# A change to a kernel

A Trainium2 kernel in Tile for eight cores. Each change is traced through the code before it is run; then its result is given, and at the end why.

## The inputs

From the reference program:

~~~python
D_MODEL = 2048
BATCH = 1
SEQ = 256
DEPTH = 2
DEC_BATCH = 1
DEC_SEQ = 512
PAST_LEN = 128
HEAD_DIM = 64
N_HEADS_TOTAL = D_MODEL // HEAD_DIM
H_C = N_HEADS_TOTAL // 4
H_A = (N_HEADS_TOTAL - H_C) // 2
H_B = N_HEADS_TOTAL - H_C - H_A
KV_A = H_A // 4
KV_B = H_B // 4
KV_C = H_C // 4
C_PATTERNS = ((128, 1), (512, 4), (2048, 16))
N_C_GROUPS = len(C_PATTERNS)
D_MIX = (H_A + H_B + H_C) * HEAD_DIM
BLOCK = 128
WIN_A = 128
GRID_W = 64
ROPE_THETA = 10000.0
T5_BUCKETS = 32
T5_MAX_DISTANCE = 1024
N_BIAS_HEADS = H_A + N_C_GROUPS * H_C
RMS_EPS = 1e-6
NEG_INF = -1e30
SPLIT_SIZES = (
    H_A * HEAD_DIM, KV_A * HEAD_DIM, KV_A * HEAD_DIM, H_A * HEAD_DIM,
    H_B * HEAD_DIM, KV_B * HEAD_DIM, KV_B * HEAD_DIM, H_B * HEAD_DIM,
    N_C_GROUPS * H_C * HEAD_DIM, N_C_GROUPS * KV_C * HEAD_DIM, N_C_GROUPS * KV_C * HEAD_DIM, H_C * HEAD_DIM,
)
D_IN_PROJ = sum(SPLIT_SIZES)
kernel_name = "hybrid_parallel_group_encoder"
_drawn_inputs = setup_float32
def setup_float32(seed: int = 0) -> dict:
    key = jax.random.key(0)
    ks = jax.random.split(key, 13)
    f32 = jnp.float32
    return {
        "x_prompt": jax.random.normal(ks[0], (BATCH, SEQ, D_MODEL), f32),
        "x_sample": jax.random.normal(ks[1], (DEC_BATCH, DEC_SEQ, D_MODEL), f32),
        "ln_g": 1.0 + 0.05 * jax.random.normal(ks[2], (DEPTH, D_MODEL), f32),
        "w_in": jax.random.normal(ks[3], (DEPTH, D_MODEL, D_IN_PROJ), f32) * D_MODEL ** -0.5,
        "q_norm_a": 1.0 + 0.05 * jax.random.normal(ks[4], (DEPTH, HEAD_DIM), f32),
        "k_norm_a": 1.0 + 0.05 * jax.random.normal(ks[5], (DEPTH, HEAD_DIM), f32),
        "sink_a": 0.5 * jax.random.normal(ks[6], (DEPTH, H_A), f32),
        "q_norm_b": 1.0 + 0.05 * jax.random.normal(ks[7], (DEPTH, HEAD_DIM), f32),
        "k_norm_b": 1.0 + 0.05 * jax.random.normal(ks[8], (DEPTH, HEAD_DIM), f32),
        "q_norm_c": 1.0 + 0.05 * jax.random.normal(ks[9], (DEPTH, HEAD_DIM), f32),
        "k_norm_c": 1.0 + 0.05 * jax.random.normal(ks[10], (DEPTH, HEAD_DIM), f32),
        "rel_bias": 0.1 * jax.random.normal(ks[11], (T5_BUCKETS, N_BIAS_HEADS), f32),
        "w_out": jax.random.normal(ks[12], (DEPTH, D_MIX, D_MODEL), f32) * D_MIX ** -0.5,
    }
def setup_float32(seed=0):
    import zlib
    import numpy as np
    out = dict(_drawn_inputs(seed))
    spreads = {}
    factors = {'ln_g': 6.004,
     'q_norm_a': 8.0,
     'k_norm_a': 8.0,
     'sink_a': 8.0,
     'q_norm_b': 8.0,
     'k_norm_b': 8.0,
     'q_norm_c': 8.0,
     'k_norm_c': 8.0,
     'rel_bias': 8.0}
    for name, (base, spread) in spreads.items():
        noise = np.random.default_rng([zlib.crc32(name.encode()), seed]).standard_normal(out[name].shape)
        drawn = base * np.exp(spread * noise) if base else spread * noise
        out[name] = jnp.asarray(drawn.astype(out[name].dtype))
    for name, factor in factors.items():
        out[name] = (out[name] * factor).astype(out[name].dtype)
    return out
def setup_inputs():
    return {k: jnp.asarray(v).astype(jnp.bfloat16) for k, v in setup_float32(0).items()}
~~~

## The kernel

This version passes the check below. Parts that the changes do not touch are left out, as marked.

~~~python
import contextlib
import math
import numpy as np
import ml_dtypes
import concourse.bass as bass
from concourse import mybir
dt = mybir.dt
ALU = mybir.AluOpType
ACTF = mybir.ActivationFunctionType
AX = mybir.AxisListType
F32, F32R, F16, BF = dt.float32, dt.float32r, dt.float16, dt.bfloat16
ALL = [list(range(8))]
EPS = 1e-6
NEG = -1e30
TOK = 768
NCH = 16
S_U2 = 1.0 / 64.0
# ... lines 18 to 22 left out
def _bucket(rel):
    half, me = 16, 8
# ... lines 25 to 89 left out
def kernel(tc, ins, outs):
# ... lines 91 to 95 left out
    rem = within(pid - hi * 4, 0, 3)
    jj = within(pid // 2 - hi * 2, 0, 1)
    cj = pid // 6
    half = within(pid - (pid // 2) * 2, 0, 1)
# ... lines 100 to 102 left out
    SB = tc.tile_pool(name="sb", bufs=1)
    UP = tc.tile_pool(name="up", bufs=1)
    ST = tc.tile_pool(name="st", bufs=1)
    WK = tc.tile_pool(name="wk", bufs=2)
    PB = tc.tile_pool(name="pb", bufs=5, space=bass.MemoryType.PSUM)
    PX = tc.tile_pool(name="px", bufs=3, space=bass.MemoryType.PSUM)
    DR = tc.tile_pool(name="dr", bufs=1, space=bass.MemoryType.DRAM)
    with SB as sb, UP as up, WK as wk, PB as pb, PX as px, DR as dr, contextlib.ExitStack() as es_:
# ... lines 111 to 114 left out
        id16 = sb.tile([128, 128], F16, name="id16", tag="id16")
# ... lines 116 to 134 left out
        with nc.allow_non_contiguous_dma(reason="small"):
# ... lines 136 to 158 left out
        for c in range(4):
            for k in range(4):
                kt = c * 4 + k
                ps = px.tile([128, TOK], BF, name="pst", tag="aux")
# ... lines 163 to 179 left out
        gln = sb.tile([2, 6, 256], BF, name="gln", tag="rb")
        nc.gpsimd.memset(gln[:], -NEG)
        pl = px.tile([4, 7 * NW], F32, name="pl", tag="aux")
        nc.tensor.matmul(pl[:], rbf[:, 0:4], oh[:], start=True, stop=True)
        nc.vector.tensor_copy(out=ln[:, :, 127 - WT:128 + WT], in_=pl[:].rearrange("p (d t) -> p d t", t=NW))
        pl2 = px.tile([2, 385], F32, name="pl2", tag="aux")
# ... lines 186 to 188 left out
        LD = dr.tile([4 * 1792 + 1536 + 512], BF, name="lines", tag="lines")
        w_in, w_out = ins["w_in"], ins["w_out"]
        def load_w(l, hook=None):
# ... lines 192 to 196 left out
            qo = ab_base + 192 * rem
            qc = [3840 + 512 * g + 64 * pid for g in range(3)]
            pieces = [
                [(0, ko[0], 64), (64, ko[1], 64)],
                [(0, ko[2], 64), (64, vo[2], 64)],
                [(0, vo[0], 64), (64, vo[1], 64)],
                [(0, qo, 64), (64, qc[0], 64)],
                [(0, qo + 64, 64), (64, qc[1], 64)],
                [(0, qo + 128, 64), (64, qc[2], 64)],
# ... lines 206 to 219 stand in the diff
            nc.sync.dma_start(out=wo[:, :, 0, :], in_=ab[0:128])
            nc.sync.dma_start(out=wo[0:64, :, 1, :], in_=ab[128:192])
# ... lines 222 to 228 stand in the diff
            def win(o, P, D, J):
                v = LD[o:o + D * 256].rearrange("(o d j) -> o d j", o=1, j=256)[:, :, 0:J]
                a = list(list(x) for x in v.ap)
                return bass.AP(v.tensor, v.offset, [[1, P]] + a[1:])
            tab = sb.tile([128, 28, 128], BF, name="tab", tag="tab")
            nc.sync.dma_start(out=tab[:], in_=win(0, 128, 28, 128))
            tp = sb.tile([128, 28, 64], BF, name="tabp", tag="tabp")
            tg = sb.tile([128, 4, 128], BF, name="tg", tag="tg")
            nc.sync.dma_start(out=tg[:], in_=win(7168 + 256, 128, 4, 128))
            tgp = sb.tile([128, 5, 64], BF, name="tgp", tag="tgp")
# ... lines 239 to 244 left out
        bones = sb.tile([128, 128], F32R, name="bones", tag="bones")
        nc.vector.tensor_copy(out=bones[:], in_=bo32[:])
        ones32 = sb.tile([128, 128], F32, name="ones32", tag="ones32")
        nc.vector.memset(ones32[:], 1.0)
        onesr = sb.tile([128, 128], F32R, name="onesr", tag="onesr")
        nc.vector.tensor_copy(out=onesr[:], in_=ones32[:])
        ones_s = sb.tile([128, 128], F32R, name="ones_s", tag="ones_s")
        nc.vector.tensor_scalar(out=ones_s[:], in0=ones32[:], scalar1=1.0 / (16 * 2048), scalar2=None, op0=ALU.mult)
        pn = px.tile([128, 14], BF, name="pn", tag="aux")
        nc.tensor.transpose(pn[:], nt[:], idb[0:14, 0:14])
        nvf = sb.tile([128, 14], F32, name="nvf", tag="nvf")
        nc.vector.tensor_copy(out=nvf[:], in_=pn[:])
# ... lines 257 to 264 stand in the diff
                    nc.vector.tensor_scalar(out=s3[:], in0=s2[:], scalar1=-1.0, scalar2=None, op0=ALU.mult)
                    sinks.append((s2, s3))
            gl2f = sb.tile([128, 2], F32, name="gl2f", tag="gl2f")
            nc.vector.tensor_scalar(out=gl2f[:], in0=nvf[:, 12:14], scalar1=S_U2, scalar2=None, op0=ALU.mult)
            return gl2f
        sinks = []
        SWAP = [(i + 16) % 32 for i in range(32)]
        qgain, kgain = [], []
        for l in range(2):
            nv = {n: nvf[:, 2 * i + l:2 * i + l + 1] for i, n in enumerate(("ka", "kb", "kc", "qa", "qb", "qc"))}
            ga = sb.tile([128, 2], F32, name=f"qg{l}", tag=f"qg{l}")
            t1 = wk.tile([128, 2], F32, name="t1", tag="tiny")
            nc.vector.tensor_scalar(out=t1[0:64, 0:1], in0=nv["qa"][0:64], scalar1=flags[0:64, 0:1], scalar2=-0.125, op0=ALU.mult, op1=ALU.mult)
            nc.vector.tensor_scalar(out=t1[0:64, 1:2], in0=nv["qb"][0:64], scalar1=flags[0:64, 1:2], scalar2=-0.125, op0=ALU.mult, op1=ALU.mult)
            nc.vector.tensor_tensor(out=ga[0:64, 0:1], in0=t1[0:64, 0:1], in1=t1[0:64, 1:2], op=ALU.add)
            nc.vector.tensor_scalar(out=ga[64:128, 0:1], in0=nv["qc"][64:128], scalar1=-0.125, scalar2=None, op0=ALU.mult)
            nc.vector.stream_shuffle(out=ga[:, 1:2], in_=ga[:, 0:1], mask=SWAP)
            qgain.append(ga)
            ka = sb.tile([128, 2], F32, name=f"kg{l}", tag=f"kg{l}")
            t3 = wk.tile([128, 3], F32, name="t3", tag="tiny3")
            for i, n in enumerate(("ka", "kb", "kc")):
                nc.vector.tensor_scalar(out=t3[:, i:i + 1], in0=nv[n], scalar1=flags[:, 3 + i:4 + i], scalar2=None, op0=ALU.mult)
            nc.vector.reduce_sum(out=ka[:, 0:1], in_=t3[:], axis=AX.X)
            nc.vector.stream_shuffle(out=ka[:, 1:2], in_=ka[:, 0:1], mask=SWAP)
            kgain.append(ka)
        kty = within(jj - cj, 0, 1)
        def rope_load(l):
            out = []
            for nm, N, gains in (("k", 384, kgain[l]), ("q", TOK, qgain[l])):
                for cs, g in (("cos", 0), ("sin", 1)):
                    P = 64 if nm == "q" else 128
# ... lines 296 to 301 left out
                    src = cst[cs][bass.ds(kty, 1), :, bass.ds(half * 384, 384)] if nm == "k" else cst[cs][bass.ds(hi, 1), 0:64, :]
                    nc.scalar.dma_start(out=b[:P, :N], in_=src.rearrange("o p t -> (o p) t"))
                    out.append((t, b, P, N, gains[:, g:g + 1]))
            return out
        def rope_scale(l, loaded, which):
            for t, b, P, N, g in loaded[2 * which:2 * which + 2]:
                nc.scalar.activation(out=t[:P, 0:N], in_=b[:P, :N], func=ACTF.Copy, scale=g[:P, :])
        rts0 = rope_load(0)
        def stats(pss, s):
            eb = sb.tile([1, TOK], F32R, name="epsb", tag="epsb")
            epb = sb.tile([128, 1], F32, name="epb", tag="epb")
            nc.vector.memset(epb[:], EPS * s * s)
            rb = sb.tile([128, TOK], F32, name="rb", tag="rb")
            for ps, a, b in pss:
                nc.vector.tensor_scalar(out=eb[:, a:b], in0=ps[0:1, :b - a], scalar1=EPS, scalar2=EPS * s * s, op0=ALU.add, op1=ALU.mult)
                nc.scalar.activation(out=rb[:, a:b], in_=ps[:, :b - a], func=ACTF.Ln, scale=s * s, bias=epb[:])
            nc.scalar.activation(out=rb[:], in_=rb[:], func=ACTF.Exp, scale=-0.5)
            return eb, rb
        def stats0():
            ms = sb.tile([128, 6], F32, name="ms", tag="ms")
            nc.vector.reduce_sum(out=ms[:], in_=ms4[:], axis=AX.X)
            dg = wk.tile([128, 6, 128], F32R, name="dg", tag="sqr")
            for b in range(6):
                nc.vector.tensor_scalar(out=dg[:, b, :], in0=id32[:], scalar1=ms[:, b:b + 1], scalar2=1.0 / 2048, op0=ALU.mult, op1=ALU.mult)
            pss = []
            for a, b in ((0, 256), (256, TOK)):
# ... lines 328 to 334 stand in the diff
        xres = sb.tile([128, 2, TOK], F32, name="xres", tag="xres")
        def load_res():
            xo = wk.tile([128, 6, 256], BF, name="xo", tag="rr")
            cs = bass.ds(pid * 256, 256)
            for b in range(2):
                nc.sync.dma_start(out=xo[b * 64:b * 64 + 64, 0:2, :], in_=XR[0][b][:, :, cs])
            nc.sync.dma_start(out=xo[:, 2:6, :], in_=XR[1][:, :, cs])
            for t in range(2):
                ps = px.tile([128, TOK], BF, name="pst", tag="aux")
# ... lines 344 to 365 stand in the diff
                    nc.tensor.matmul(acc[:, :b - a], lw(kt), u[:, kt, a:b], start=kt == 0, stop=kt == NCH - 1)
# ... lines 367 to 372 stand in the diff
        def rev(ap):
            v = ap.rearrange("p (b c) -> p b c", c=128)
# ... lines 375 to 381 stand in the diff
            r = wk.tile([128, TOK], F32, name="r", tag="rr")
            def ssq(a, b):
                ps = px.tile([128, 512], F32, name="pss", tag="aux")
                nc.tensor.matmul(ps[:, :b - a], bones[:], sq[:, a:b], start=True, stop=False)
                nc.tensor.matmul(ps[:, :b - a], onesr[0:1, :], ebrow(a, b), start=False, stop=True)
                nc.scalar.activation(out=r[:, a:b], in_=ps[:, :b - a], func=ACTF.Ln)
            pend = None
            for piece in pieces:
                if pend is not None:
                    ssq(*pend)
                    pend = None
                if piece is not None:
                    ps, a, b = piece
                    nc.scalar.activation(out=sq[:, a:b], in_=ps, func=ACTF.Square)
# ... lines 396 to 421 stand in the diff
        def layer(l, u, weights, get_stats, rts):
            wts, wo = weights
            hsl = bass.ds(half * 384, 384)
# ... lines 425 to 468 stand in the diff
                    yield
                gc = wk.tile([128, TOK], F16, name="gc", tag="w768")
                nc.vector.tensor_scalar(out=gc[:], in0=gr[:], scalar1=-40.0, scalar2=None, op0=ALU.max)
                yield
                ge = wk.tile([128, TOK], F32, name="ge", tag="rr")
                nc.scalar.activation(out=ge[:], in_=gc[:], func=ACTF.Exp, scale=-1.0)
                nc.scalar.activation(out=ge[:], in_=ge[:], func=ACTF.Ln, bias=1.0)
                gs = wk.tile([128, TOK], F16, name="gs", tag="rr")
                nc.scalar.activation(out=gs[:], in_=ge[:], func=ACTF.Exp, scale=-1.0)
# ... lines 478 to 487 stand in the diff
            KB = ktt[:].bitcast(F32) if l == 0 else ktt[:]
            sdc = hi * 2 + 4
            for i in range(3):
                x64 = within((rem * 3 + i) // 4, 0, 2) * 64
                nc.sync.dma_start(out=KB[0:64, i, :].rearrange("p (h t) -> p h t", h=2), in_=kd[bass.ds(hi * 2, 2), bass.ds(x64, 64), :].rearrange("h r t -> r h t"))
            for h_ in range(2):
                nc.sync.dma_start(out=KB[64:128, :, h_ * 384:h_ * 384 + 384], in_=kd[bass.ds(sdc + h_, 1), :, :].rearrange("o (x r) t -> r (o x) t", x=3))
            for h_ in range(2):
                for i in range(3):
                    x64 = within((rem * 3 + i) // 4, 0, 2) * 64
                    vsrc = vall[:, bass.ds(hi * 2 + h_, 1), :].rearrange("p o (b c) -> p (o b) c", c=192)
                    nc.gpsimd.tensor_copy(out=V[:, h_ * 3:h_ * 3 + 3, i, :], in_=vsrc[:, :, bass.ds(x64, 64)])
                vsrc = vall[:, bass.ds(sdc + h_, 1), :].rearrange("p o (b c d) -> p (o b) c d", c=3, d=64)
# ... lines 501 to 507 stand in the diff
            tab, tabp, tg, tgp = TABS
            class Unit:
                def __init__(self, nq, pw, strips, nkb, vmap, ph, mt, qc0, snk, mix, post=None):
                    self.a = (nq, pw, strips, nkb, vmap, ph, mt, qc0, snk, mix)
                    self.post = post
                def A(self):
                    nq, pw, strips, nkb, vmap, ph, mt, qc0, snk, mix = self.a
                    self.p = wk.tile([128, 1024], F16, name="p", tag="p", bufs=4)
                    self.den = wk.tile([128, 2], F32, name="den", tag="den", bufs=8)
                    self.nm = wk.tile([128, 2], F32, name="nm", tag="nm", bufs=8)
                    self.same = sum(len(x[2]) for x in strips) != nq
                    if self.same:
                        m0 = wk.tile([128, 2], F32, name="m0", tag="m0", bufs=8)
                    exps = []
                    gi = 0
                    for si, (mms, bias, groups) in enumerate(strips):
                        s = pb.tile([128, 512], F32, name="s", tag="sc")
                        for c0, n, qb, i, ks in mms:
                            p0 = (i // 3) * 64
                            nc.tensor.matmul(s[:, c0:c0 + n], qt[i % 3][p0:p0 + 64, qb * 128:qb * 128 + 128], kt[i % 3][p0:p0 + 64, ks:ks + n], start=True, stop=True)
                        for (jq, c0, w, pc), bs in zip(groups, bias):
                            sv = s[:, c0:c0 + w]
                            if len(bs.shape) == 3:
                                sv = sv.rearrange("p (a b) -> p a b", a=bs.shape[1])
                            if self.same:
                                acc = m0[:, 0:1] if si == 0 else self.nm[:, 0:1]
                                init = -NEG if si == 0 else m0[:, 0:1]
                            else:
                                acc = self.nm[:, gi:gi + 1]
                                init = -NEG if snk is None else snk[1]
                            nc.vector.tensor_tensor_reduce(out=sv, in0=bs, in1=sv, scale=1.0, scalar=init, op0=ALU.add, op1=ALU.min, accum_out=acc)
                            exps.append((s, jq, c0, w, pc, gi))
                            gi += 1
                    for s, jq, c0, w, pc, g in exps:
                        nc.scalar.activation(out=self.p[:, pc:pc + w], in_=s[:, c0:c0 + w], func=ACTF.Exp, bias=self.nm[:, jq:jq + 1], scale=-1.0, accum_out=self.den[:, g:g + 1])
                    if snk is not None:
                        self.es = wk.tile([128, 2], F32, name="es", tag="es", bufs=8)
                        nc.scalar.activation(out=self.es[:, 0:nq], in_=self.nm[:, 0:nq], func=ACTF.Exp, bias=snk[0])
                def C(self):
                    nq, pw, strips, nkb, vmap, ph, mt, qc0, snk, mix = self.a
                    den = self.den
                    if snk is not None:
                        nc.vector.tensor_tensor(out=den[:, :nq], in0=den[:, :nq], in1=self.es[:, :nq], op=ALU.add)
                    elif self.same:
                        nc.vector.tensor_tensor(out=den[:, 0:1], in0=den[:, 0:1], in1=den[:, 1:2], op=ALU.add)
                    ri = wk.tile([128, 2], F32, name="ri", tag="ri", bufs=8)
                    nc.vector.reciprocal(out=ri[:, :nq], in_=den[:, :nq])
                    self.dg = wk.tile([128, 2, 128], F16, name="dgh", tag="dgh", bufs=3)
                    for jq in range(nq):
                        nc.vector.tensor_scalar(out=self.dg[:, jq, :], in0=j16[:], scalar1=ri[:, jq:jq + 1], scalar2=None, op0=ALU.mult)
                def D(self):
# ... lines 559 to 561 left out
                    self.pt = wk.tile([128, 6, 256], F16, name="pt", tag="pt", bufs=2)
                    per = 512 // Q
                    for k0 in range(0, nkb, per):
                        kn = min(per, nkb - k0)
                        pp = px.tile([128, 512], F32, name="pp", tag="aux")
                        for k in range(kn):
                            for jq in range(nq):
                                nc.tensor.matmul(pp[:, k * Q + jq * 128:k * Q + jq * 128 + 128], p[:, jq * pw + (k0 + k) * 128:jq * pw + (k0 + k) * 128 + 128], dg[:, jq, :], start=True, stop=True)
# ... lines 570 to 576 stand in the diff
                def E(self):
                    nq, pw, strips, nkb, vmap, ph, mt, qc0, snk, mix = self.a
                    Q = nq * 128
                    y = px.tile([128, 256], F32, name="y", tag="aux")
                    nmm = len(vmap)
                    for m, (k, blk, slot, q0, q1) in enumerate(vmap):
                        nc.tensor.matmul(y[ph:ph + 64, q0:q1], V[:, blk, slot, :], self.pt[:, k, q0:q1], start=m == 0, stop=m == nmm - 1)
                    mc = qc0 - 256 if qc0 >= 256 else qc0
                    nc.vector.scalar_tensor_tensor(out=mix[ph:ph + 64, mt, mc:mc + Q], in0=y[ph:ph + 64, 0:Q], scalar=S_MIX, in1=sg[mt][ph:ph + 64, qc0:qc0 + Q], op0=ALU.mult, op1=ALU.mult)
                    if self.post is not None:
                        self.post()
            def run_units(units, t0, t1, filler):
# ... lines 589 to 602 stand in the diff
            fl = lambda ap: ap.rearrange("p a b -> p (a b)")
            TB = lambda i, r: fl(tab[:, 7 * i + 3 - r:7 * i + 7 - r, :])
            TP = lambda i, b: fl(tabp[:, 7 * i + 2 - 2 * b:7 * i + 6 - 2 * b, :])
            SK = lambda i: (sinks[l][0][:, i:i + 1], sinks[l][1][:, i:i + 1])
# ... lines 607 to 620 left out
            mixS = late.tile([128, 2, 512], F16, name=f"mixS{l}", tag="mixS")
            mixP = late.tile([128, 2, 256], F16, name=f"mixP{l}", tag="mixP")
            if l == 0:
                for b in range(2):
                    t = sb.tile([128, 512], BF, name=f"tpc{b}", tag=f"tpc{b}")
# ... lines 626 to 628 left out
                    TPC.append(t)
            mall = up.tile([128, 8, 2, TOK], F16, name=f"mall{l}", tag=f"mall{l}", offset=0)
            box = []
            cnt = []
            def send(k):
                def f():
                    cc = box[0]
                    out, src = ((mall[:, :, 0, 256:TOK], mixS[:, 0, :]), (mall[:, :, 1, 256:TOK], mixS[:, 1, :]), (mall[:, :, :, 0:256], mixP[:]))[k]
                    pat = "R p t -> S p R t" if k < 2 else "R p a t -> S p R a t"
                    cnt.append(cc.remote_dma_broadcast_einops(out, src, remote_sem=cc.sems[k], repeat=pat))
# ... lines 639 to 648 stand in the diff
            with tc.collective(replica_groups=ALL, shared_outs=[mall[:]], sems=3) as cc:
                box.append(cc)
                units[5].post = send(0)
                run_units(units, 5, len(units) + 3, None)
                cc.wait_inc(cc.sems[0], cnt[0], acquire=[mall[:, :, 0, 256:TOK]])
                cc.wait_inc(cc.sems[1], cnt[1], acquire=[mall[:, :, 1, 256:TOK]])
                cc.wait_inc(cc.sems[2], cnt[2], acquire=[mall[:, :, :, 0:256]])
# ... lines 656 to 658 left out
        rope_scale(1, rts1, 0)
        rope_scale(1, rts1, 1)
        weights1 = load_w(1)
        u2 = up.tile([128, 8, 2, TOK], F16, name="u2", tag="u2", offset=24576)
        pall = wk.tile([128, TOK], F32, name="pall", tag="w768")
        with tc.collective(replica_groups=ALL, shared_outs=[u2[:], pall[:]], sems=2) as cc:
            ns = []
            for pi, (c0, c1, mx_) in enumerate(((256, TOK, "mixS"), (0, 256, "mixP"))):
                N = c1 - c0
                u2l = late.tile([128, 2, N], F16, name=f"u2l{pi}", tag=mx_)
                sqs = []
                for t in range(2):
                    acc = pb.tile([128, 512], F32, name="acc", tag="sc")
                    for k in range(16):
                        nc.tensor.matmul(acc[:, :N], wo[:, k // 2, k % 2, t * 128:(t + 1) * 128], mall[:, k // 2, k % 2, c0:c1], start=k == 0, stop=k == 15)
                    nc.vector.scalar_tensor_tensor(out=xres[:, t, c0:c1], in0=acc[:, :N], scalar=1.0 / S_MIX, in1=xres[:, t, c0:c1], op0=ALU.mult, op1=ALU.add)
                    nc.scalar.activation(out=u2l[:, t, :], in_=xres[:, t, c0:c1], func=ACTF.Copy, scale=gl2f_[0][:, t:t + 1])
                    sq = wk.tile([128, TOK], F32R, name="sq", tag="sqr")
                    nc.gpsimd.tensor_tensor(out=sq[:, :N], in0=xres[:, t, c0:c1], in1=xres[:, t, c0:c1], op=ALU.mult)
                    sqs.append(sq)
                part = wk.tile([16, 512], F32, name="part", tag="rr")
                ps = px.tile([128, 512], F32, name="pss", tag="aux")
                for t in range(2):
                    nc.tensor.matmul(ps[:, :N], onesr[:], sqs[t][:, :N], start=t == 0, stop=t == 1)
                nc.vector.tensor_copy(out=part[:, :N], in_=ps[0:16, :N])
                n = cc.remote_dma_broadcast_einops(u2[:, :, :, c0:c1], u2l[:], remote_sem=cc.sems[pi], repeat="R p a t -> S p R a t")
                n += cc.remote_dma_broadcast_einops(pall[:, c0:c1], part[:, :N], remote_sem=cc.sems[pi], repeat="R p c -> S (R p) c")
                ns.append((n, c0, c1))
            for pi, (n, c0, c1) in enumerate(ns):
                cc.wait_inc(cc.sems[pi], n, acquire=[u2[:, :, :, c0:c1], pall[:, c0:c1]])
        def stats1():
            pallr = wk.tile([128, TOK], F32R, name="pallr", tag="sqr")
            nc.vector.tensor_copy(out=pallr[:], in_=pall[:])
            pss = []
            for a, b in ((256, TOK), (0, 256)):
# ... lines 694 to 700 stand in the diff
        xf = late.tile([128, 6, 256], BF, name="xf", tag="kt")
        with tc.collective(replica_groups=ALL, shared_outs=[oall[:]], sems=6) as cc:
            ns = []
            for b in (2, 3, 4, 5, 0, 1):
                ps = px.tile([128, 256], F32, name="pso", tag="aux")
                for k in range(16):
                    nc.tensor.matmul(ps[:], mall[:, k // 2, k % 2, b * 128:(b + 1) * 128], wo[:, k // 2, k % 2, :], start=k == 0, stop=k == 15)
                xt = px.tile([128, 256], F32, name="xt", tag="aux")
                for t in range(2):
                    nc.tensor.transpose(xt[:, t * 128:(t + 1) * 128], xres[:, t, b * 128:(b + 1) * 128], id32[:])
                xs_ = wk.tile([128, 256], F32, name="xs_", tag="rr")
                nc.scalar.copy(out=xs_[:], in_=xt[:])
                nc.vector.scalar_tensor_tensor(out=xf[:, b, :], in0=ps[:], scalar=1.0 / S_MIX, in1=xs_[:], op0=ALU.mult, op1=ALU.add)
                n = cc.remote_dma_broadcast_einops(oall[:, :, b, :], xf[:, b, :], remote_sem=cc.sems[b], repeat="R p c -> S p R c")
                ns.append((b, n))
            for b, n in ns:
                cc.wait_inc(cc.sems[b], n, acquire=[oall[:, :, b, :]])
# ... lines 718 to 723 left out
~~~

## The check

Each version is built for the chip and then run in the instruction-level simulator with its race detector on. The run must end, and the outputs must be finite and agree with the reference within bounds. A version can fail by a data race, a semaphore race, a deadlock, NaN or inf, wrong values, a read of memory that it has not written, or a refusal by the build. The simulator fills memory that was never written with NaN and refuses most reads of bytes that still belong to an earlier tile. Tile gives a tile its slot at its first write; tiles of one tag take their slots in the order in which the code first writes them, while other ready work may be reordered; a deadlock over slots is found when the kernel is built.

## Change 1, to the kernel above

~~~diff
--- before.py
+++ after.py
@@ -206,14 +206,14 @@
                 [(0, qo + 1152, 128)],
                 [(0, qo + 1280, 64), (64, 6144 + 64 * pid, 64)],
             ]
-            wts = []
-            for i, pc in enumerate(pieces):
+            wts = [None] * 8
+            for n_, i in enumerate((0, 1, 2, 3, 6, 4, 5, 7)):
+                if n_ == 6 and hook is not None:
+                    hook()
                 t = sb.tile([128, NCH, 128], BF, name=f"w{l}_{i}", tag="w", bufs=5)
-                for d0, c0, n in pc:
+                for d0, c0, n in pieces[i]:
                     nc.sync.dma_start(out=t[:, :, d0:d0 + n], in_=W[:, :, bass.ds(c0, n)])
-                wts.append(t)
-            if hook is not None:
-                hook()
+                wts[i] = t
             wo = sb.tile([128, 8, 2, 256], BF, name=f"wo{l}", tag="wo")
             ab = w_out[l][0:1536, bass.ds(pid * 256, 256)].rearrange("(r s) c -> s r c", s=192)
             cc_ = w_out[l][1536:2048, bass.ds(pid * 256, 256)].rearrange("(r s) c -> s r c", s=64)
@@ -222,7 +222,13 @@
             nc.sync.dma_start(out=wo[64:128, :, 1, :], in_=cc_)
             return wts, wo
         TABS = []
+        SKB = []
         def load_tables():
+            with nc.allow_non_contiguous_dma(reason="small"):
+                for l in range(2):
+                    sk = sb.tile([128, 3], BF, name=f"skb{l}", tag=f"skb{l}")
+                    nc.sync.dma_start(out=sk[:], in_=ins["sink_a"][l:l + 1, bass.ds(rem * 3, 3)].to_broadcast([128, 3]))
+                    SKB.append(sk)
             nc.sync.dma_start(out=LD[0:4 * 1792].rearrange("(p l) -> p l", p=4), in_=ln[:].rearrange("p d t -> p (d t)"))
             for k in range(2):
                 nc.sync.dma_start(out=LD[7168 + 768 * k:7168 + 768 * k + 768].rearrange("(p l) -> p l", p=1), in_=gln[k:k + 1, 3 * k:3 * k + 3, :].rearrange("p d t -> p (d t)"))
@@ -257,8 +263,7 @@
         def load_sinks():
             with nc.allow_non_contiguous_dma(reason="small"):
                 for l in range(2):
-                    sk = sb.tile([128, 3], BF, name=f"skb{l}", tag=f"skb{l}")
-                    nc.gpsimd.dma_start(out=sk[:], in_=ins["sink_a"][l:l + 1, bass.ds(rem * 3, 3)].to_broadcast([128, 3]))
+                    sk = SKB[l]
                     s2 = sb.tile([128, 3], F32, name=f"sk{l}", tag=f"sk{l}")
                     nc.vector.tensor_scalar(out=s2[:], in0=sk[:], scalar1=flags[:, 0:1], scalar2=flags[:, 2:3], op0=ALU.mult, op1=ALU.add)
                     s3 = sb.tile([128, 3], F32, name=f"nsk{l}", tag=f"nsk{l}")
@@ -328,7 +333,7 @@
                 ps = px.tile([128, 512], F32, name="msb", tag="aux")
                 nc.tensor.matmul(ps[:, :b - a], onesr[:], dg[:, a // 128:b // 128, :].rearrange("p b t -> p (b t)"), start=True, stop=True)
                 pss.append((ps, a, b))
-            return stats(pss, 1.0)
+            return pss, 1.0
         es_.close()
         es_.__enter__()
         late = es_.enter_context(tc.tile_pool(name="late", bufs=1, reuse_waits="tile"))
@@ -344,22 +349,23 @@
                 for b in range(6):
                     nc.tensor.transpose(ps[:, b * 128:(b + 1) * 128], xo[:, b, t * 128:(t + 1) * 128], idb[:])
                 nc.vector.tensor_copy(out=xres[:, t, :], in_=ps[:])
-        def proj(l, wt, u, dyn):
-            if l == 0:
-                wr = []
-                for q in range(4):
-                    t = wk.tile([128, 4, 128], F32R, name="wr", tag="wr", bufs=5)
-                    nc.gpsimd.tensor_copy(out=t[:], in_=wt[:, q * 4:q * 4 + 4, :])
-                    wr.append(t)
-                lw = lambda kt: wr[kt // 4][:, kt % 4, :]
-            else:
-                lw = lambda kt: wt[:, kt, :]
-            if dyn:
-                acc = pb.tile([128, 512], F32, name="acc", tag="sc")
-                for kt in range(NCH):
-                    nc.tensor.matmul(acc[:, 0:384], lw(kt), u[:, kt, bass.ds(half * 384, 384)], start=kt == 0, stop=kt == NCH - 1)
-                yield (acc[:, 0:384], 0, 384)
-                return
+        def casts(l, wt, eng):
+            if l:
+                return lambda kt: wt[:, kt, :]
+            wr = []
+            for q in range(4):
+                t = wk.tile([128, 4, 128], F32R, name="wr", tag="wr", bufs=5)
+                eng.tensor_copy(out=t[:], in_=wt[:, q * 4:q * 4 + 4, :])
+                wr.append(t)
+            return lambda kt: wr[kt // 4][:, kt % 4, :]
+        def mm_kv(lw, u):
+            acc = pb.tile([128, 512], F32, name="acc", tag="sc")
+            for kt in range(NCH):
+                nc.tensor.matmul(acc[:, 0:384], lw(kt), u[:, kt, bass.ds(half * 384, 384)], start=kt == 0, stop=kt == NCH - 1)
+            return acc[:, 0:384]
+        def proj(l, wt, u, eng, lw=None):
+            if lw is None:
+                lw = casts(l, wt, eng)
             for a, b in ((256, TOK), (0, 256)):
                 acc = pb.tile([128, 512], F32, name="acc", tag="sc")
                 for kt in range(NCH):
@@ -367,6 +373,19 @@
                     if kt in ((5, 10) if a else (7,)):
                         yield None
                 yield (acc[:, :b - a], a, b)
+        def chain(gens):
+            prev = None
+            for g in gens:
+                for _ in range(5):
+                    if prev is not None:
+                        next(prev, None)
+                    next(g)
+                    yield
+                if prev is not None:
+                    drain(prev)
+                prev = g
+            for _ in prev:
+                yield
         def drain(g):
             for _ in g:
                 pass
@@ -375,7 +394,8 @@
             a = [list(x) for x in v.ap]
             a[-1][0] = -1
             return bass.AP(v.tensor, v.offset + 127, a)
-        def normed_g(l, pieces, N, ebrow, cosg, sing, dst, P, extra=None):
+        def normed_g(l, pieces, ebrow, cosg, sing, dst, teng):
+            N, P = TOK, 64
             RD = F32 if l == 0 else F16
             sq = wk.tile([128, TOK], F32R, name="sq", tag="sqr")
             raw = wk.tile([128, TOK], RD, name="raw", tag="w768")
@@ -396,26 +416,20 @@
                     nc.scalar.copy(out=raw[:, a:b], in_=ps)
                     pend = (a, b)
                 yield
-            if extra is not None:
-                extra(raw)
             ssq(*pend)
             yield
             r2 = r if l == 0 else wk.tile([128, TOK], F16, name="r2", tag="rr")
             t1 = wk.tile([128, TOK], RD, name="t1q", tag="w768")
-            (nc.gpsimd if l == 0 and N == TOK else nc.vector).tensor_tensor(out=t1[:P, :N], in0=raw[:P, :N], in1=cosg[:P, :N], op=ALU.mult)
+            teng.tensor_tensor(out=t1[:P, :N], in0=raw[:P, :N], in1=cosg[:P, :N], op=ALU.mult)
             sh = wk.tile([128, TOK], RD, name="sh", tag="sqr")
             nc.vector.stream_shuffle(out=sh[:P, :N], in_=raw[:P, :N], mask=SWAP)
             nc.vector.tensor_tensor(out=sh[:P, :N], in0=sh[:P, :N], in1=sing[:P, :N], op=ALU.mult)
             nc.vector.tensor_tensor(out=t1[:P, :N], in0=t1[:P, :N], in1=sh[:P, :N], op=ALU.add)
             nc.scalar.activation(out=r2[:, :N], in_=r[:, :N], func=ACTF.Exp, scale=-0.5)
             yield
-            D = dst.shape[0]
-            if N == TOK:
-                blk = lambda ap: ap.rearrange("p (b c) -> p b c", c=128)
-                nc.vector.tensor_tensor(out=rev(dst[:P]), in0=blk(t1[:P, :N]), in1=blk(r2[:P, :N]), op=ALU.mult)
-                nc.vector.scalar_tensor_tensor(out=rev(dst[P:D]), in0=blk(raw[P:D, :N]), scalar=qgain[l][P:D, 0:1], in1=blk(r2[P:D, :N]), op0=ALU.mult, op1=ALU.mult)
-            else:
-                nc.vector.tensor_tensor(out=dst, in0=t1[:D, :N], in1=r2[:D, :N], op=ALU.mult)
+            blk = lambda ap: ap.rearrange("p (b c) -> p b c", c=128)
+            nc.vector.tensor_tensor(out=rev(dst[:P]), in0=blk(t1[:P, :N]), in1=blk(r2[:P, :N]), op=ALU.mult)
+            nc.vector.scalar_tensor_tensor(out=rev(dst[P:128]), in0=blk(raw[P:128, :N]), scalar=qgain[l][P:128, 0:1], in1=blk(r2[P:128, :N]), op0=ALU.mult, op1=ALU.mult)
             yield
         gl2f_ = []
         TPC = []
@@ -425,44 +439,17 @@
             KD = F32 if l == 0 else F16
             QD = F32R if l == 0 else F16
             ckg, skg, cqg, sqg = [x[0] for x in rts]
-            if l == 0:
-                rope_scale(l, rts, 0)
             kA = sb.tile([128, 384], KD, name=f"kA{l}", tag="kA")
             kB = sb.tile([64, 384], KD, name=f"kB{l}", tag="kB")
             vA = sb.tile([128, 384], F16, name=f"vA{l}", tag="vA")
             vB = sb.tile([128, 384], F16, name=f"vB{l}", tag="vB")
-            ebk = lambda a, b: eb[0:1, hsl]
-            acc0 = next(proj(l, wts[0], u, True))
-            eb, rb = get_stats()
-            rbk = wk.tile([128, 384], F32, name="rbk", tag="rbk", bufs=1)
-            nc.scalar.copy(out=rbk[:], in_=rb[:, hsl])
-            drain(normed_g(l, iter([acc0]), 384, ebk, ckg, skg, kA[:], 128))
-            drain(normed_g(l, proj(l, wts[1], u, True), 384, ebk, ckg, skg, kB[:], 64,
-                           extra=lambda raw: nc.vector.tensor_tensor(out=vB[64:128, :], in0=raw[64:128, 0:384], in1=rbk[64:128, :], op=ALU.mult)))
-            acc = next(proj(l, wts[2], u, True))
-            nc.vector.tensor_tensor(out=vA[:], in0=acc[0], in1=rbk[:], op=ALU.mult)
-            vs = sb.tile([128, 3, 192], F16, name=f"vs{l}", tag="vs")
-            pv = px.tile([128, 3, 192], F16, name="pv", tag="aux")
-            for b in range(3):
-                nc.tensor.transpose(pv[:, b, 0:128], vA[:, b * 128:(b + 1) * 128], id16[:])
-                nc.tensor.transpose(pv[:, b, 128:192], vB[64:128, b * 128:(b + 1) * 128], id16[64:128, 64:128])
-            nc.vector.tensor_copy(out=vs[:], in_=pv[:])
-            kd = dr.tile([8, 192, 384], KD, name=f"kd{l}", tag=f"kd{l}")
-            vall = late.tile([128, 8, 576], F16, name=f"vall{l}", tag="vall")
-            with tc.collective(replica_groups=ALL, shared_outs=[kd[:], vall[:]], sems=1) as cc:
-                (sm,) = cc.sems
-                n = cc.remote_dma_broadcast_einops(kd[:, 0:128, :], kA[:], remote_sem=sm, repeat="R p c -> S R p c")
-                n += cc.remote_dma_broadcast_einops(kd[:, 128:192, :], kB[:], remote_sem=sm, repeat="R p c -> S R p c")
-                n += cc.remote_dma_broadcast_einops(vall[:], vs[:].rearrange("p a b -> p (a b)"), remote_sem=sm, repeat="R p c -> S p R c")
-                cc.wait_inc(sm, n, acquire=[kd[:], vall[:]])
-            ebq = lambda a, b: eb[0:1, a:b]
             qt = [late.tile([128, TOK], QD, name=f"qt{i}_{l}", tag=f"qt{i}") for i in range(3)]
             sg = [late.tile([128, TOK], F16, name=f"sg{i}_{l}", tag=f"sg{i}") for i in range(2)]
-            def do_q(i):
-                return normed_g(l, proj(l, wts[3 + i], u, False), TOK, ebq, cqg, sqg, qt[i][:], 64)
-            def do_g(i):
+            def do_q(i, ceng, teng, lw=None):
+                return normed_g(l, proj(l, wts[3 + i], u, ceng, lw), lambda a, b: eb[0:1, a:b], cqg, sqg, qt[i][:], teng)
+            def do_g(i, ceng):
                 gr = wk.tile([128, TOK], F16, name="gr", tag="w768")
-                for piece in proj(l, wts[6 + i], u, False):
+                for piece in proj(l, wts[6 + i], u, ceng):
                     if piece is not None:
                         ps, a, b = piece
                         nc.vector.tensor_tensor(out=gr[:, a:b], in0=ps, in1=rb[:, a:b], op=ALU.mult)
@@ -478,10 +465,82 @@
                 yield
                 nc.vector.tensor_tensor(out=sg[i][:], in0=gr[:], in1=gs[:], op=ALU.mult)
                 yield
-            if l == 0:
-                rope_scale(l, rts, 1)
-            drain(do_q(0))
-            drain(do_g(0))
+            kd = dr.tile([8, 192, 384], KD, name=f"kd{l}", tag=f"kd{l}")
+            vall = late.tile([128, 8, 576], F16, name=f"vall{l}", tag="vall")
+            ET = mybir.EngineType
+            with tc.collective(replica_groups=ALL, shared_outs=[kd[:], vall[:]], sems=2) as cc:
+                with tc.manual_schedule(engines={ET.PE, ET.DVE, ET.Activation, ET.Pool}):
+                    lws = [casts(l, wts[i], nc.gpsimd) for i in (0, 1, 2, 3)]
+                    a0 = mm_kv(lws[0], u)
+                    a1 = mm_kv(lws[1], u)
+                    pss, s_u = get_stats()
+                    if l == 0:
+                        rope_scale(l, rts, 0)
+                    def kv_in(acc):
+                        sq = wk.tile([128, TOK], F32R, name="sq", tag="sqr")
+                        raw = wk.tile([128, TOK], KD, name="raw", tag="w768")
+                        nc.scalar.activation(out=sq[:, 0:384], in_=acc, func=ACTF.Square)
+                        nc.scalar.copy(out=raw[:, 0:384], in_=acc)
+                        return sq, raw
+                    def kv_rope(raw, P):
+                        t1 = wk.tile([128, TOK], KD, name="t1q", tag="w768")
+                        nc.vector.tensor_tensor(out=t1[:P, 0:384], in0=raw[:P, 0:384], in1=ckg[:P, 0:384], op=ALU.mult)
+                        sh = wk.tile([128, TOK], KD, name="sh", tag="sqr")
+                        nc.vector.stream_shuffle(out=sh[:P, 0:384], in_=raw[:P, 0:384], mask=SWAP)
+                        nc.vector.tensor_tensor(out=sh[:P, 0:384], in0=sh[:P, 0:384], in1=skg[:P, 0:384], op=ALU.mult)
+                        nc.vector.tensor_tensor(out=t1[:P, 0:384], in0=t1[:P, 0:384], in1=sh[:P, 0:384], op=ALU.add)
+                        return t1
+                    def kv_ssq(sq):
+                        ps = px.tile([128, 512], F32, name="pss", tag="aux")
+                        nc.tensor.matmul(ps[:, 0:384], bones[:], sq[:, 0:384], start=True, stop=False)
+                        nc.tensor.matmul(ps[:, 0:384], onesr[0:1, :], eb[0:1, hsl], start=False, stop=True)
+                        r = wk.tile([128, TOK], F32, name="r", tag="rr")
+                        nc.scalar.activation(out=r[:, 0:384], in_=ps[:, 0:384], func=ACTF.Ln)
+                        r2 = r if l == 0 else wk.tile([128, TOK], F16, name="r2", tag="rr")
+                        nc.scalar.activation(out=r2[:, 0:384], in_=r[:, 0:384], func=ACTF.Exp, scale=-0.5)
+                        return r2
+                    sq0, raw0 = kv_in(a0)
+                    eb, rb = stats(pss, s_u)
+                    rbk = wk.tile([128, 384], F32, name="rbk", tag="rbk", bufs=1)
+                    nc.scalar.copy(out=rbk[:], in_=rb[:, hsl])
+                    a2 = mm_kv(lws[2], u)
+                    r0 = kv_ssq(sq0)
+                    t0 = kv_rope(raw0, 128)
+                    nc.vector.tensor_tensor(out=kA[:], in0=t0[:, 0:384], in1=r0[:, 0:384], op=ALU.mult)
+                    n = cc.remote_dma_broadcast_einops(kd[:, 0:128, :], kA[:], remote_sem=cc.sems[0], repeat="R p c -> S R p c")
+                    sq1, raw1 = kv_in(a1)
+                    q0g = do_q(0, None, nc.vector, lws[3])
+                    next(q0g)
+                    r1 = kv_ssq(sq1)
+                    nc.vector.tensor_tensor(out=vB[64:128, :], in0=raw1[64:128, 0:384], in1=rbk[64:128, :], op=ALU.mult)
+                    t1 = kv_rope(raw1, 64)
+                    nc.vector.tensor_tensor(out=kB[:], in0=t1[:64, 0:384], in1=r1[:64, 0:384], op=ALU.mult)
+                    n += cc.remote_dma_broadcast_einops(kd[:, 128:192, :], kB[:], remote_sem=cc.sems[0], repeat="R p c -> S R p c")
+                    nc.vector.tensor_tensor(out=vA[:], in0=a2, in1=rbk[:], op=ALU.mult)
+                    if l == 0:
+                        rope_scale(l, rts, 1)
+                    next(q0g)
+                    next(q0g)
+                    vs = sb.tile([128, 3, 192], F16, name=f"vs{l}", tag="vs")
+                    pv = px.tile([128, 3, 192], F16, name="pv", tag="aux")
+                    for b in range(3):
+                        nc.tensor.transpose(pv[:, b, 0:128], vA[:, b * 128:(b + 1) * 128], id16[:])
+                        nc.tensor.transpose(pv[:, b, 128:192], vB[64:128, b * 128:(b + 1) * 128], id16[64:128, 64:128])
+                    nc.vector.tensor_copy(out=vs[:], in_=pv[:])
+                    nv_ = cc.remote_dma_broadcast_einops(vall[:], vs[:].rearrange("p a b -> p (a b)"), remote_sem=cc.sems[1], repeat="R p c -> S p R c")
+                    next(q0g)
+                    next(q0g)
+                    g0g = do_g(0, nc.vector)
+                    for _ in range(5):
+                        next(q0g, None)
+                        next(g0g)
+                    q1g = do_q(1, nc.vector, nc.vector)
+                    for _ in range(5):
+                        next(g0g, None)
+                        next(q1g)
+                    drain(q1g)
+                cc.wait_inc(cc.sems[0], n, acquire=[kd[:]])
+                cc.wait_inc(cc.sems[1], nv_, acquire=[vall[:]])
             ktt = late.tile([128, 3, TOK], QD, name=f"kt_{l}", tag="kt")
             kt = [ktt[:, i, :] for i in range(3)]
             V = late.tile([128, 6, 6, 64], F16, name=f"V{l}", tag="V")
@@ -501,7 +560,6 @@
                 nc.gpsimd.tensor_copy(out=V[:, h_ * 3:h_ * 3 + 3, 3:6, :], in_=vsrc)
             if l == 0:
                 gl2f_.append(load_sinks())
-            drain(do_q(1))
             if l == 0:
                 load_res()
             ev = [0]
@@ -570,7 +628,7 @@
                         dst = self.pt[:, k0:k0 + kn, 0:Q]
                         src = pp[:, 0:kn * Q].rearrange("p (k q) -> p k q", q=Q)
                         ev[0] += 1
-                        if ev[0] % 2 == 0:
+                        if ev[0] % 3 == 0:
                             nc.vector.tensor_copy(out=dst, in_=src)
                         else:
                             nc.scalar.copy(out=dst, in_=src)
@@ -589,14 +647,14 @@
                 n = len(units)
                 with tc.manual_schedule(engines={mybir.EngineType.PE, mybir.EngineType.DVE, mybir.EngineType.Activation}):
                     for t in range(t0, t1):
+                        if t < n:
+                            units[t].A()
+                        if 0 <= t - 1 < n:
+                            units[t - 1].C()
                         if 0 <= t - 3 < n:
                             units[t - 3].E()
                         if 0 <= t - 2 < n:
                             units[t - 2].D()
-                        if t < n:
-                            units[t].A()
-                        if 0 <= t - 1 < n:
-                            units[t - 1].C()
                         if filler is not None:
                             next(filler, None)
                             next(filler, None)
@@ -639,10 +697,7 @@
                 return f
             units = ab_s(0) + ab_s(1) + ab_s(2) + [c_s(r, send(1) if r == 3 else None) for r in range(4)] + [ab_p(i) for i in range(3)] + [c_p(send(2))]
             units[3].post = None
-            def fill():
-                yield from do_q(2)
-                yield from do_g(1)
-            f = fill()
+            f = chain([do_q(2, nc.gpsimd, nc.gpsimd if l == 0 else nc.vector), do_g(1, nc.gpsimd)])
             run_units(units, 0, 5, f)
             with tc.manual_schedule(engines={mybir.EngineType.PE, mybir.EngineType.DVE, mybir.EngineType.Activation}):
                 drain(f)
@@ -694,7 +749,7 @@
                 ps = px.tile([128, 512], F32, name="msb", tag="aux")
                 nc.tensor.matmul(ps[:, :b - a], ones_s[:], pallr[:, a:b], start=True, stop=True)
                 pss.append((ps, a, b))
-            return stats(pss, S_U2)
+            return pss, S_U2
         wo, mall = layer(1, u2[:].rearrange("p r a t -> p (r a) t"), weights1, stats1, rts1)
         oall = up.tile([128, 8, 6, 256], BF, name="oall", tag="oall", offset=24576)
         os_ = outs[0].rearrange("o (i r) c -> r (o i) c", r=4), outs[1].rearrange("o (i r) c -> r (o i) c", r=4)
~~~

### Trace

**1. The diff, hunk by hunk.**
- `load_w`: load order 0,1,2,3,6,4,5,7 into tag `w` (5 slots); `hook()` runs before the seventh load.
- `load_tables` / `load_sinks`: the `skb{l}` loads move from the Pool queue to SP, through the list `SKB`.
- `stats0`, `stats1`: return `(pss, s)`; `stats` runs later.
- `proj` is split into `casts` (tag `wr`, 5 slots), `mm_kv` (tag `sc`) and `proj`; `chain` is new.
- `normed_g`: only the q case remains; engine `teng`.
- `layer`: k/v projection, q0, g0 and q1 move inside the k/v collective, in a `manual_schedule` that now includes Pool; semaphores go from 1 to 2. Tags `sqr`, `w768`, `rr`, `aux`, `sc`, `wr`.
- `drain(do_q(1))` goes; `ev[0] % 3`; `run_units` order becomes A, C, E, D; `fill` becomes `chain`.

**2. Weights.** Does any load wait for a release that depends on it? The first five tiles are 0,1,2,3,6. Tile 4 needs the slot of w0, tile 5 that of w1, tile 7 that of w2. For `l == 0` these are released by the casts of `lws`; for `l == 1` by `mm_kv` a0, a1, a2. Uses come in the order 0,1,2,3,6,4,5,7, so nothing is used before its load can start. `wts[i] = t` keeps the index meaning: 0 to 2 k/v, 3 to 5 q, 6 and 7 gates. This closes.

**3. Hook and `rb`.** `gln` has tag `rb`, one slot, so `rb` in `stats` waits for the table DMAs that read `gln`. Those now sit behind the w4 load, which waits only for the four casts of w0. Those casts take 4 of 5 free `wr` slots and need no statistics. No cycle. The line that passes the hook is left out; `tab, tabp, tg, tgp = TABS` needs it to have run for layer 0, and `SKB.append(sk)` runs in the same function. `sk` is BF, as is `sink_a`, so the SP queue does no cast; the Trainium skill's DMA page ties cast and accumulate to GpSimd, and this plain load does neither. `rem * 3` is at most 9, and 9 + 3 = 12 = `H_A`: in bounds.

**4. `wr` at layer 0.** Sixteen casts stand on Pool before the first matmul, with five slots. Do they lock up? Cast 5 waits for tile 0, read by a0's matmuls kt 0 to 3. PE's list is a0, a1, msb, a2, and so on; a0 needs only casts 0 to 3. Cast 15 needs tile 10 = `lws[2][2]`, read by a2. PE reaches a2 before anything that reads tile 15, and before `kv_ssq`. Each engine's own order therefore lets the other advance. This rests on `manual_schedule(engines=...)` ordering each named engine's list by itself; were the order one list over all engines, cast 5 would stand before its release. The argument names engines, which fits the first reading, but no printed line settles it. The DVE casts for g0 (tiles 16 to 19) need tiles 11 to 14. Those are read by a2 and by q0's matmuls, all issued by q0's fifth `next`, before `next(g0g)`. Casts for q1 follow all of g0's matmuls. This closes on that reading.

**5. PSUM.** `sc` has 5 slots: a0, a1, a2, then q0's two accumulators. g0's first takes a0's, released by `kv_in(a0)`. `aux` has 3: two `msb` live until `stats`, `pss` of `kv_ssq(sq0)` takes the third, the next follow `stats`. 5 + 3 = 8 banks. No lock.

**6. `w768`, 2 slots.** First writes: raw0, t0, raw1, t1, raw(q0), t1q(q0), gr, gc, raw(q1), t1q(q1). raw1 needs raw0, last read in `kv_rope(raw0, 128)`, earlier. t1 needs t0, read by `kA`, earlier. raw(q0) appears at q0's third `next`, after `vB` and `kv_rope(raw1, 64)`.

q0 yields eight times: 5 pieces, ssq, rope, dst. Five `next` calls precede the loop, so rounds 1, 2, 3 are ssq, rope, dst. g0's `gr` is first written at its third `next`, in round 3 after dst has released raw(q0). Then g0's calls 6, 7, 8 are gc, ge/gs, sg; q1's raw comes in round 3 after `sg[i]` has read `gr`. Every release precedes the write that needs it.

**7. `sqr` and `rr`.** `sqr`: dg, sq0, sh, sq1, sh, sq(q0), sh(q0), sq(q1), sh(q1): each needs the tile two before, already read. `rr` at layer 0: r0, r1, r(q0), ge, gs, r(q1); at layer 1 `r` and `r2` alternate and `r2` of k is read by `kA` or `kB` before the second next `r2`. Both close.

**8. Values of the k/v path.** The order is Square, copy, stats, `ssq` with `eb[0:1, hsl]`, rope, product. `vB[64:128]` takes `raw1[64:128]` and `rbk[64:128]`, the same quadrant. `kB` takes rows 0 to 63. `vA` reads a2 from PSUM and `rbk` from SBUF: one PSUM input, as the Trainium skill's PSUM page demands. `eb`, `rb` and `rbk` are assigned before `kv_ssq` and before q0 is created. `rope_scale(l, rts, 0)` precedes `kv_rope`, and `rope_scale(l, rts, 1)` precedes q0's rope at its seventh `next`. Every written value has its source.

**9. Semaphores.** `cc.sems[0]` gets kA's and kB's increments, and one wait takes the sum `n`; `cc.sems[1]` gets `nv_`. Could a partial count pass a wait? There is only the wait for the whole sum on each, so a mixed count cannot satisfy it early. V and KB are filled after the waits, which acquire `kd` and `vall`. Remote sends need nothing from a peer that the peer holds back behind its own wait.

**10. `run_units`.** At t the order is A(t), C(t-1), E(t-3), D(t-2). `p` bufs 4: A(t) needs p(t-4), read by D at t-2. `dgh` bufs 3: C(t-1) needs dg(t-4), read earlier. `pt` bufs 2: D(t-2) needs pt(t-4), read by E at t-1. `pp` may take two `aux` tiles, each copied out in D. The split at t = 5 leaves E(2), D(3), C(4), A(5) next: consistent.

**11. qt[2] before its reader.** Unit 4 seems to be the first of `ab_s(2)` (the builder of units is left out); A(4) precedes the filler of t = 4. Two `next` calls per trip make 8 by the end of t = 3. `chain`: calls 1 to 5 advance q2 alone; calls 6, 7, 8 advance q2 to its sixth, seventh and eighth yields, the last writing dst. So `qt[2]` is written by call 8, exactly in time and as early as with `fill`. `sg[1]` is complete after `drain(f)`, before E(4) at t = 7; E(0) and E(1) in the first call come well after `sg[0]`. In `chain`, `gr` is written in call 8 after dst.

**12. Operand rules.** `nc.gpsimd` ops here read SBUF only (`raw`, `cosg`, weights). `ev[0] % 3` only moves copies between DVE and ACT, both able to read PSUM. No tag grows.

**13. Weighing.** No fault was found. The riskiest new access is the run of sixteen Pool casts over five `wr` slots; it closes by `a0 = mm_kv(lws[0], u)` being able to start after four casts. If one fault is to appear, a slot deadlock at build is the likeliest. The forecast is a pass.

Verdict before the run: it passes the check (chance of passing: 77 in 100).

### Result

The version passed the check.

## Why change 1 passed

A near version deadlocked:

~~~text
concourse.bass_interp.DeadlockException: Deadlock detected!
Tile gr_680 (needed by I-717, InstTensorTensor from kernel.py::455) is waiting for a slot of tag 'w768' of pool 'wk' (bufs=2); all of that tag's slots are held by raw_608, t1q_705.
Tile mall0_870 (needed by I-1136, InstRemoteDMABroadcastHostgenTriggerAnt from kernel.py::704) is waiting for a slot of tag 'mall0' (without tag= or offset=, a tile's tag is its name) of pool 'up' (bufs=1); live tiles on the bytes of that tag's free slots: u1_170.
If the tiles on a line above must be live at the same time, raise bufs= for their tag or give some of them another tag.
[cut]
~~~

From that version to this one:

~~~diff
--- before.py
+++ after.py
@@ -378,7 +378,7 @@
             for g in gens:
                 for _ in range(5):
-                    next(g)
                     if prev is not None:
                         next(prev, None)
+                    next(g)
                     yield
                 if prev is not None:
@@ -533,10 +533,10 @@
                     g0g = do_g(0, nc.vector)
                     for _ in range(5):
+                        next(q0g, None)
                         next(g0g)
-                        next(q0g, None)
                     q1g = do_q(1, nc.vector, nc.vector)
                     for _ in range(5):
+                        next(g0g, None)
                         next(q1g)
-                        next(g0g, None)
                     drain(q1g)
                 cc.wait_inc(cc.sems[0], n, acquire=[kd[:]])
~~~

The easiest place to break is tag `w768`: q0 and g0 are interleaved in a `manual_schedule` that fixes DVE's order, and the tag has two slots.

After five `next(q0g)` calls, q0's `raw` holds a slot and its `t1q` takes the other in round 2 of the first loop. Both are freed only by q0's eighth step, whose `rev(dst...)` writes run on DVE in round 3. In that same round g0's third step first writes `gr`, also on DVE. With `next(q0g, None)` ahead of `next(g0g)`, dst stands before `gr` and the slot comes free.

The near version had them swapped: `gr_680` waits while `raw_608` and `t1q_705` hold the tag, and their last reader is queued behind it on DVE. `mall0` is a consequence: `u1_170` cannot be released.

The instance is q0/g0, as `gr_680` is numbered below `mall0_870`, and `mall` is created before `chain` runs. `chain` had the same swap between q2 and g1, and would likely have locked too (not run).

The rule, an engine in manual order cannot reach a release queued behind its own wait, comes from the code and the message.

On a chip. No chip run of this version is shown, and a pass in the simulator leaves that open.

The trace in hindsight. The forecast was right. Step 6 decided it: it counted q0's eight yields, put dst in round 3, and set `gr` in "round 3 after dst", the pair that the near version issued the other way round. Step 11 did the same for `chain`: "`gr` is written in call 8 after dst".

Step 4's reading that each listed engine keeps its own list was an assumption; the pass agrees with it for the sixteen casts over five `wr` slots. Step 13 ranked those casts as the riskiest place, while the near version broke at step 6's. Step 11 rested on the left-out builder of units, and step 3 on the left-out line that passes the hook.

To carry over. When two generators are interleaved in a manual schedule and share a two-slot tag, count their yields and check that the step releasing a slot is issued on that engine before the step that first writes the next tile.
